# A change to a kernel

A Trainium2 kernel in raw Bass. Each change is traced through the code before it is run; then its result is given, and at the end why.

## The inputs

From the reference program:

~~~python
D_MODEL = 1024
BATCH = 1
SEQ = 256
DEPTH = 2
D_MIX = 2 * D_MODEL
SSD_WIDTH = D_MIX // 2
SSD_HEAD_DIM = 64
SSD_HEADS = SSD_WIDTH // SSD_HEAD_DIM
SSD_GROUPS = 2
SSD_STATE = 64
SSD_CONV = 4
SSD_CHUNK = 128
D_XBC = SSD_WIDTH + 2 * SSD_GROUPS * SSD_STATE
D_SSD_IN = SSD_WIDTH + D_XBC + SSD_HEADS
MLSTM_WIDTH = D_MIX // 4
MLSTM_HEAD_DIM = 128
MLSTM_HEADS = MLSTM_WIDTH // MLSTM_HEAD_DIM
MLSTM_CONV = 4
MLSTM_CHUNK = 128
D_MLSTM_IN = 2 * MLSTM_WIDTH + 2 * MLSTM_HEADS
RWKV_WIDTH = D_MIX // 4
RWKV_HEAD_DIM = 64
RWKV_HEADS = RWKV_WIDTH // RWKV_HEAD_DIM
RWKV_DECAY_RANK = 64
RWKV_AAA_RANK = 64
RWKV_GATE_RANK = 128
D_RWKV_IN = 3 * RWKV_WIDTH + RWKV_DECAY_RANK + RWKV_AAA_RANK + RWKV_GATE_RANK
D_IN = D_SSD_IN + D_MLSTM_IN + D_RWKV_IN
D_FF = 2816
FFN_HALF = 0.5
EPS = 1e-6
RWKV_GN_EPS = 64e-5
_first_inputs = first_inputs
_narrow_inputs = first_inputs
DEPTH_2 = 1
ATTN_WIDTH = D_MODEL // 2
CONV_WIDTH = D_MODEL - ATTN_WIDTH
HEAD_DIM = 64
CONV_K = 3
def setup_inputs(seed=0):
    out = dict(first_inputs(seed))
    for name, value in second_inputs(seed + 1).items():
        if name != "x":
            out[name + "_2"] = value
    return out
def setup_inputs(seed=0):
    import zlib
    import numpy as np
    out = dict(_drawn_inputs(seed))
    spreads = {}
    factors = {}
    for name, (base, spread) in spreads.items():
        noise = np.random.default_rng([zlib.crc32(name.encode()), seed]).standard_normal(out[name].shape)
        drawn = base * np.exp(spread * noise) if base else spread * noise
        out[name] = jnp.asarray(drawn.astype(out[name].dtype))
    for name, factor in factors.items():
        out[name] = (out[name] * factor).astype(out[name].dtype)
    return out
~~~

## The kernel

This version passes the check below. Parts that the changes do not touch are left out, as marked.

~~~python
import collections
from contextlib import ExitStack
import numpy as np
import concourse.bass as bass
from concourse import mybir
F32 = mybir.dt.float32
I32 = mybir.dt.int32
F32R = mybir.dt.float32r
ALU = mybir.AluOpType
ACT = mybir.ActivationFunctionType
AX = mybir.AxisListType
T = 256
# ... lines 13 to 26 left out
    at, out = 0, {}
# ... lines 28 to 49 left out
def in2_at(d, j):
    return 2 * IN2_ORDER.index(2 * d + j // 2) + j % 2
# ... lines 52 to 57 left out
def blocks():
    out = []
    def ffn(f, gu, dn, l):
        for j in range(NF):
            out.append((gu, l, ("pair", j)))
            if f < 4 and j in ada_up(f):
                out.append(("w_ada_2", 0, ("two", 6 * f + ada_up(f).index(j))))
        for n in range(KT):
            out.append((dn, l, ("rows", n, 0)))
            out.append((dn, l, ("rows", n, 1)))
# ... lines 68 to 79 left out
class Signal:
    known = False
    def __init__(self, sem):
        self.sem, self.n, self.at = sem, 0, {}
    def up(self, *event):
        self.n += 1
        if event:
            self.at[event] = self.n
        return self.sem, 1
    def on(self, *event):
        return self.sem, self.at[event] if Signal.known else 1
    def last(self):
        return self.sem, self.n
    def clear(self):
        self.n, self.at = 0, {}
class Blank:
    def wait_ge(self, sem, n):
        return self
    def then_inc(self, sem, n):
        return self
    def matmul(self, *a, **k):
        return self
    def transpose(self, *a, **k):
        return self
    def activation(self, *a, **k):
        return self
    def tensor_tensor(self, *a, **k):
        return self
    def tensor_scalar(self, *a, **k):
        return self
    def scalar_tensor_tensor(self, *a, **k):
        return self
# ... lines 112 to 125 left out
        self.do, self.passed = engine, {}
    def wait_ge(self, sem, n):
        if n > self.passed.get(id(sem), 0):
            self.passed[id(sem)] = n
            self.do.wait_ge(sem, n)
# ... lines 131 to 133 left out
        before = len(out)
        for turn in turns:
            s = turn.split()[0]
            if s != turn and not allowed(turn, done):
                continue
            if done[s] < steps[s] and needs(s, done[s], done):
                out.append(s)
                done[s] += 1
        assert len(out) > before, done
    return out
# ... lines 144 to 159 stand in the diff
    for turn in MIXER_ORDER.split():
        name, _, times = turn.partition("*")
        order.extend([name] * int(times or 1))
    assert collections.Counter(order) == steps, (collections.Counter(order), steps)
    return order
def second_order_of(steps):
    attends = [f"att{j}" for j in range(4)]
    turns = ["proj", "conv", "att0", "att1", "proj", "att2", "att3", "norm0", "first", "norm1"]
    def needs(s, k, done):
        if s == "conv":
            return done["proj"] >= min(2 * in2_at(5, k) + 4, steps["proj"])
        if s in attends:
            j = attends.index(s)
            return done["proj"] >= {0: 2 * in2_at(1, j) + 4, 4: 2 * in2_at(2, j) + 6}.get(k, 0)
        if s == "norm1" and k == 0:
            return done["conv"] == steps["conv"] and done["first"] >= 6
        if s == "norm1" and k == 2:
            return done["first"] == steps["first"]
        if s == "norm0" and k == 0:
            return all(done[n] == steps[n] for n in attends)
        if s == "first":
            return done["proj"] == steps["proj"] and done["norm0"] == steps["norm0"]
        return True
    return in_turns(steps, turns, needs)
def hybrid_kernel(nc, xin, wst, lp, sp2, cst, out):
    ctx = ExitStack()
    with ctx:
# ... lines 187 to 199 left out
        r_pe, r_act, r_dve, r_pool = sig("r_pe"), sig("r_act"), sig("r_dve"), sig("r_pool")
        l_pe, l_act, l_dve = ([sig(f"l_{n}{j}") for j in range(4)] for n in ("pe", "act", "dve"))
# ... lines 202 to 212 left out
        banks = ctx.enter_context(nc.psum_tensor("banks", [128, 8, 512], F32))
        bank = [banks[:, i, :] for i in range(8)]
# ... lines 215 to 227 left out
        X = sb("X", [128, KT, T])
# ... lines 229 to 233 left out
        K64 = sb("K64", [128, 10, 64])
# ... lines 235 to 240 left out
        KP = sb("KP", [128, 80])
        with ExitStack() as part_a:
# ... lines 243 to 245 left out
            LATE = sa("LATE", [128, 16 * T])
# ... lines 247 to 249 left out
            YV = sa("YV", [128, 1344])
            GG = sa("GG", [128, 4, T])
            BC = sa("BC", [128, 2, T])
            GAP = sa("GAP", [128, 640])
            XE = sa("XE", [128, 2048])
            BIG = sa("BIG", [128, 16 * T])
# ... lines 256 to 260 left out
            Y = sa("Y", [128, 16, T])
# ... lines 262 to 297 left out
        def lpc(name, i=0, p=slice(0, 128)):
            return LP[p, LC[name] + i:LC[name] + i + 1]
# ... lines 300 to 405 left out
        def dve_rsqrt(e, signal, src, n, scale, bias, at, event, floor=False):
# ... lines 407 to 497 left out
        i64, lt0 = K64[:, 0, :], K64[:, 9, :]
# ... lines 499 to 633 left out
        def act_ffn(e, f):
# ... lines 635 to 681 left out
            for n in range(KT):
                for h in range(2):
                    if h == 1:
                        src = X2 if f == 4 else X
# ... lines 686 to 835 left out
        us, r_, k_, v_ = tiles(0, 14), tiles(0, 4), tiles(4, 4), tiles(8, 4)
        lw, cu, aa, kn = (late(4 * i) for i in range(4))
        p64 = slice(0, 64)
        rate, mst, scl, w0h, a0h, oka, mid, gf1, m2 = (KP[:, a:b] for a, b in (
# ... lines 840 to 980 left out
                    e.do.activation(TT2[:, i % 3, :], tile_bank(i)[:, 0:T], ACT.Tanh, scale=0.5).then_inc(*p_act.up("first", l, i))
# ... lines 982 to 988 left out
            e.do.tensor_tensor(UP[:, i % 3, 1:T + 1], tile_bank(i)[:, 0:T], ACC[:, :], ALU.mult).then_inc(*p_dve.up("first", l, i))
# ... lines 990 to 1060 left out
        up = UP[:, :, :].rearrange("p n t -> p (n t)")
# ... lines 1062 to 1255 left out
            e.do.tensor_tensor(ex, nmm, cum, ALU.subtract).then_inc(*s_dve.up("rows", l))
# ... lines 1257 to 1334 left out
        yv = YV[:, 0:1024].rearrange("p (n t) -> p n t", t=T)
        ST = YV[:, 1024:1280]
# ... lines 1337 to 1384 left out
        def act_rwkv(e, l):
# ... lines 1386 to 1392 left out
            e.do.activation(gl, gl, ACT.Identity, scale=0.5, bias=halves).then_inc(*r_act.up("gl", l))
            e.wait_ge(*r_dve.on("a0h", l))
            for j in range(4):
                e.wait_ge(*r_pe.on("lora", l, j))
                e.do.activation(lw[:, j, :], bank[2 + j][:, 0:T], ACT.Tanh, scale=0.5, bias=w0h[:, j:j + 1]).then_inc(*r_act.up())
                e.do.activation(aa[:, j, :], bank[2 + j][:, T:2 * T], ACT.Tanh, scale=0.5, bias=a0h[:, j:j + 1]).then_inc(*r_act.up("lora", l, j))
                e.wait_ge(*r_act.last())
                e.do.activation(lw[:, j, :], lw[:, j, :], ACT.Identity, scale=0.5 * LOGW, bias=rates).then_inc(*r_act.up("rate", l, j))
            yield
            for j in range(4):
                e.wait_ge(*r_pe.on("g", l, j))
                e.do.activation(GG[:, j, :], bank[2 + j][:, 0:T], ACT.Copy).then_inc(*r_act.up("g", l, j))
            yield
            for j in range(4):
                e.do.activation(sq_[:, j * T:j * T + T], k_[:, j, :], ACT.Square, scale=lpc("kk", j)).then_inc(*r_act.up("sq", l, j))
            e.do.activation(fl(aa), fl(aa), ACT.Identity, scale=0.5, bias=halves).then_inc(*r_act.up("aa", l))
            yield
            for j in range(4):
                e.do.activation(kn[:, j, :], k_[:, j, :], ACT.Copy, scale=lpc("kk", j)).then_inc(*r_act.up("kn", l, j))
            yield
            for j in range(4):
                e.wait_ge(*r_pe.on("keys", l))
                e.wait_ge(*r_act.last())
                e.do.activation(sq_[:, j * T:j * T + T], aa[:, j, :], ACT.Identity, scale=lpc("ka", j), bias=oka[:, j:j + 1]).then_inc(
# ... lines 1417 to 1421 left out
            e.wait_ge(*r_dve.on("scl", l))
            e.do.activation(scl, scl, ACT.Exp).then_inc(*r_act.up("scl", l))
            for j in range(4):
                e.wait_ge(*r_dve.on("lw", l, j))
                e.do.activation(lw[:, j, :], lw[:, j, :], ACT.Exp).then_inc(*r_act.up("lw", l, j))
                e.do.activation(e1[:, j * T:j * T + T], cu[:, j, :], ACT.Exp).then_inc(*r_act.up())
                e.do.activation(cu[:, j, :], cu[:, j, :], ACT.Exp, scale=-1.0).then_inc(*r_act.up("cu", l, j))
# ... lines 1429 to 1431 left out
        def dve_rwkv(e, l):
# ... lines 1433 to 1436 left out
            for j in range(4):
                e.wait_ge(*r_act.on("rate", l, j))
                e.do.tensor_tensor_scan(cu[:, j, :], BEGINS[:, :], lw[:, j, :], 0.0, ALU.mult, ALU.add).then_inc(*r_dve.up("cu", l))
# ... lines 1440 to 1445 left out
            e.do.tensor_copy(rx_.rearrange("p (n d) -> p n d", d=64), rn.unsqueeze(2).to_broadcast([128, 16, 64])).then_inc(*r_dve.up("rx", l))
            yield
            for j in range(4):
                q = sq_[:, j * T:j * T + T]
                e.wait_ge(*r_act.on("key", l, j))
                e.do.tensor_tensor(k_[:, j, :], k_[:, j, :], q, ALU.mult).then_inc(*r_dve.up())
                e.wait_ge(*r_dve.last())
                e.do.scalar_tensor_tensor(q, r_[:, j, :], lpc("rk", j), k_[:, j, :], ALU.mult, ALU.mult).then_inc(*r_dve.up("rk", l))
            yield
            for j in range(4):
                b = bank[2 + j]
                e.wait_ge(*r_pe.on("bx", l, j))
                e.do.tensor_tensor(Y[:, 12 + j, :], b[:, 0:T], v_[:, j, :], ALU.mult).then_inc(*r_dve.up())
                e.do.tensor_tensor(kn[:, j, :], kn[:, j, :], b[:, T:2 * T], ALU.mult).then_inc(*r_dve.up())
                e.wait_ge(*r_dve.last())
                e.do.tensor_tensor(aa[:, j, :], aa[:, j, :], kn[:, j, :], ALU.mult).then_inc(*r_dve.up("aa", l, j))
                yield
            e.do.tensor_tensor(scl3, cu4[:, :, 0:3, 63], cu4[:, :, 0:3, 31], ALU.subtract).then_inc(*r_dve.up())
            e.wait_ge(*r_dve.last())
            e.do.tensor_tensor(scl3, scl3, cu4[:, :, 1:4, 31], ALU.add).then_inc(*r_dve.up("scl", l))
            e.do.tensor_copy(mid4, cu4[:, :, :, 31]).then_inc(*r_dve.up())
            for j in range(4):
                c4 = cu[:, j, :].rearrange("p (c t) -> p c t", c=4)
                if j == 0:
                    e.wait_ge(*r_dve.last())
                e.do.tensor_tensor(c4, c4, mid[:, 4 * j:4 * j + 4].unsqueeze(2).to_broadcast([128, 4, 64]), ALU.subtract).then_inc(*r_dve.up())
                e.wait_ge(*r_dve.last())
                e.do.tensor_tensor(lw[:, j, :], cu[:, j, :], lw[:, j, :], ALU.subtract).then_inc(*r_dve.up("lw", l, j))
            yield
            for j in range(4):
                e.wait_ge(*r_act.on("lw", l, j))
                e.do.tensor_tensor(kn[:, j, :], kn[:, j, :], lw[:, j, :], ALU.mult).then_inc(*r_dve.up("kn lw", l, j))
                e.wait_ge(*r_act.on("cu", l, j))
                e.do.tensor_tensor(aa[:, j, :], aa[:, j, :], cu[:, j, :], ALU.mult).then_inc(*r_dve.up("aa cu", l, j))
                if j != 2:
                    yield
            e.do.tensor_tensor(fl(k_), fl(k_), fl(cu), ALU.mult).then_inc(*r_dve.up("k", l))
            e.do.tensor_tensor(fl(r_), fl(r_), e1, ALU.mult).then_inc(*r_dve.up("r", l))
# ... lines 1484 to 1486 left out
                    for j in range(3)] + [(RW[:, 768:1536], sq2, RW[:, 1536:1728])]
        vkb = LATE[:, 0:2048].rearrange("p (a j n) -> p a j n", a=2, j=4)
        bk2 = BIG[:, 14 * T:16 * T]
        half = (slice(0, 64), slice(64, 128))
        def level(i):
            return K64[:, 1 + i, :].unsqueeze(1).to_broadcast([128, 4, 64])
        def c4(x):
            return x.rearrange("p (c t) -> p c t", c=4)
        eye4 = i64.unsqueeze(1).to_broadcast([128, 4, 64])
# ... lines 1496 to 1658 stand in the diff
            for j in range(4):
                e.wait_ge(*l_act[j].on("y", l))
                e.do.matmul(bank[2 + j][:, 0:T], cen, yv[:, j, :], start=True, stop=True).then_inc(*r_pe.up("cen", l, j))
            yield
            e.wait_ge(*r_dve.on("lw gg", l, 0))
            for j in range(4):
                e.wait_ge(*r_act.on("squares", l, j))
                for c in range(2):
                    o, s = (c * 4 + j) * 2, j * T + c * 128
# ... lines 1668 to 1679 left out
        def act_fin(e, l):
# ... lines 1681 to 1686 left out
            for j in range(4):
                e.wait_ge(*r_dve.on("y", l, j))
                e.do.activation(y_parts(12 + j)[0], Y[:, 12 + j, :], ACT.Copy).then_inc(*r_act.up("yh", l, 12 + j))
            yield
        def dve_fin(e, l):
            for j in range(4):
                e.wait_ge(*r_act.on("squares", l, j))
                e.do.scalar_tensor_tensor(yv[:, j, :], bank[2 + j][:, 0:T], lpc("lw", j), GG[:, j, :], ALU.mult, ALU.mult).then_inc(
# ... lines 1695 to 1700 left out
            e.do.tensor_copy(frx.rearrange("p (n d) -> p n d", d=64), rn.unsqueeze(2).to_broadcast([128, 16, 64])).then_inc(*r_dve.up("heads rx", l))
            yield
            for j in range(4):
                q, o = yv[:, j, :], Y[:, 12 + j, :]
# ... lines 1705 to 1723 left out
        def pe_ssd(e, l):
            b = bank[7]
            if l == 0:
                e.wait_ge(*in_act.on("lt0"))
            e.wait_ge(*p_dve.on("fourth", l, 19))
            e.wait_ge(*f_dve.on("add", 2 * l, 7))
            for g in range(2):
                for c in range(2):
                    s, pg, o = c * 128, slice(64 * g, 64 * g + 64), (2 * c + g) * 128
# ... lines 1733 to 1796 left out
        def act_ssd(e, l):
            b = bank[7]
            e.wait_ge(*d_pe.on("cb", l))
            e.wait_ge(*p_pe.on("tile", l, 13))
            e.do.activation(MS[:, 0:512], b[:, :], ACT.Copy).then_inc(*d_act.up("cb", l))
            yield
            e.wait_ge(*d_pe.on("bt", l))
            e.do.activation(bt, b[:, 0:128], ACT.Copy).then_inc(*d_act.up("bt", l))
            e.wait_ge(*d_dve.on("dte", l))
            e.do.activation(dte, dte, ACT.Exp).then_inc(*d_act.up("dte", l))
            yield
            for c in range(2):
                yield
                yield
                if c == 0:
                    yield
                    e.wait_ge(*d_pe.on("S0", l))
                    e.do.activation(S0, b[:, :], ACT.Copy).then_inc(*d_act.up("S0", l))
                    yield
                for i in range(4):
                    m4 = m4s[i % 2]
                    e.wait_ge(*d_dve.on("rows", l, c, i))
                    e.do.activation(m4, m4, ACT.Exp).then_inc(*d_act.up("m4", l, c, i))
                    if c:
                        for g in range(2):
                            pg, n = slice(64 * g, 64 * g + 64), 2 * (i % 2)
                            e.do.activation(ces[g][pg, n:n + 2, :], b[pg, 256 * g:256 * g + 256].rearrange("p (h l) -> p h l", h=2), ACT.Exp).then_inc(
                                *d_act.up("ce", l, i))
                    yield
                    yield
            for g in range(2):
                if g:
                    yield
                e.wait_ge(*d_dve.on("gated", l, g))
                e.do.activation((xd, xe)[g].rearrange("p (n t) -> p n t", t=T), Y[:, 4 * g:4 * g + 4, :], ACT.Square).then_inc(*d_act.up("sq", l, g))
            for _ in range(5):
                yield
            for k in range(8):
                e.wait_ge(*d_dve.on("normed", l, k))
                e.do.activation(y_parts(k)[0], Y[:, k, :], ACT.Copy).then_inc(*d_act.up("yh", l, k))
                if k % 2:
                    yield
            yield
        def dve_ssd(e, l):
# ... lines 1841 to 1926 left out
        def act_ahead(e, l):
            e.wait_ge(*d_pe.on("mix", l, 1, 3))
            e.wait_ge(*d_dve.on("mix", l, 1, 3))
            act_high(e, out_turn(l, 0), free=True)
            for _ in range(5):
                yield
            for j in range(4):
                e.wait_ge(*l_pe[j].on("Y", l, 3))
            for n in (1, 2):
                act_high(e, out_turn(l, n), free=True)
            for _ in range(3):
                yield
        def dve_ahead(e, l):
            e.wait_ge(*s_pe.on("out", l, 3))
            e.wait_ge(*s_dve.on("h", l, 3))
            e.wait_ge(*p_dve.on("second", l, 31))
            low_half(e, out_turn(l, 0), 0)
            yield
            low_half(e, out_turn(l, 0), 1)
            for _ in range(4):
                yield
            for j in range(4):
                e.wait_ge(*l_pe[j].on("Y", l, 3))
            dve_low(e, out_turn(l, 1), free=True)
            low_half(e, out_turn(l, 2), 0)
            yield
            low_half(e, out_turn(l, 2), 1)
            yield
            yield
# ... lines 1956 to 1998 left out
                e.do.tensor_tensor(X[:, n, :], bank[n][:, 0:T], X[:, n, :], ALU.add).then_inc(*o_dve.up("add", l, n))
# ... lines 2000 to 2047 left out
                e.wait_ge(*(f_dve.on("add", 3, i) if i < 4 else q_act.on("tile", i - 2 if i >= 6 else i - 4)))
# ... lines 2049 to 2369 left out
        def pe_norm_x2(e, name):
# ... lines 2371 to 2382 left out
            pe_rows(e, b_pe, ("rows", name), bank[7], SM[:, 162:164])
            if name == "mid":
                pe_idle(e, bank[0][:, 0:T], 6)
        def dve_norm_mid(e):
            e.wait_ge(*b_pe.on("sums", "mid"))
            dve_rsqrt(e, b_dve, bank[6][:, 0:2], 2, 1.0 / D, EPS, 160, ("rstd", "mid"))
            e.wait_ge(*b_pe.on("rows", "mid"))
            for k in range(KT):
                e.do.scalar_tensor_tensor(X[:, k, :], X2[:, k, :], g2[:, k:k + 1], bank[7][:, 0:T], ALU.mult, ALU.mult).then_inc(*b_dve.up("normed", k))
# ... lines 2392 to 2396 left out
        def x_low2(e, k):
            e.wait_ge(*b_act.on("xnh2", k))
            e.do.scalar_tensor_tensor(XQL[:, k, 0:T], X[:, k, :], sh2[:, k:k + 1], XQH[:, k, 0:T].bitcast(F32), ALU.add, ALU.subtract).then_inc(
                *b_dve.up("xnl2", k))
        def act_norm_mid(e):
            for k in range(KT):
                e.wait_ge(*b_dve.on("normed", k))
                e.do.activation(XQH[:, k, 0:T], X[:, k, :], ACT.Identity, bias=sh2[:, k:k + 1]).then_inc(*b_act.up("xnh2", k))
                if k % 2:
                    e.do.activation(X[:, k, :], X[:, k, :], ACT.Identity, bias=sh2[:, k:k + 1]).then_inc(*b_act.up("x", k))
            for n in (2, 3):
                act_high(e, turn_of("w_out_2", 0, ("two", n)) + AHEAD)
        def pool_norm_mid(e):
            for k in range(1, KT, 2):
                e.wait_ge(*b_act.on("x", k))
                e.do.tensor_tensor(XQL[:, k, 0:T], X[:, k, :], XQH[:, k, 0:T].bitcast(F32), ALU.subtract).then_inc(*b_pool.up("xnl2", k))
        def dve_norm_end(e):
            e.wait_ge(*b_pe.on("sums", "end"))
            dve_rsqrt(e, b_dve, bank[6][:, 0:2], 2, 1.0 / D, EPS, 160, ("rstd", "end"))
            e.wait_ge(*b_pe.on("rows", "end"))
            for k in range(KT):
                e.do.scalar_tensor_tensor(X[:, k, :], X2[:, k, :], spc("gfin", k), bank[7][:, 0:T], ALU.mult, ALU.mult).then_inc(*b_dve.up("result", k))
        def together(order, parts):
            for name in order:
                if name in parts:
                    next(parts[name], None)
        SECOND = ["proj", "conv", "att0", "att1", "att2", "att3", "norm0", "norm1", "first"]
        def tensor_strands(e, l):
            if l == DEPTH:
                return {"proj": pe_project2(e), "norm0": pe_norm2(e, 0), "norm1": pe_norm2(e, 1), "first": pe_out2_first(e),
# ... lines 2427 to 2446 stand in the diff
            return {"scan": pool_scan(e, l), "fin": pool_fin(e, l), "ssd": pool_ssd(e, l)}
        orders = [None] * (DEPTH + 1)
        def tensor(e):
            pe_begin(e)
            for l in range(DEPTH):
                pe_ffn(e, 2 * l)
                together(orders[l], tensor_strands(e, l))
                pe_out(e, l)
                pe_ffn(e, 2 * l + 1)
# ... lines 2456 to 2498 left out
        def sync(e):
            for half in range(2):
                at = slice(1024 * half, 1024 * half + 1024)
# ... lines 2502 to 2504 left out
                e.do.dma_start(X[:, 4 * half:4 * half + 4, :], xin[:, 4 * half:4 * half + 4, :]).then_inc(s_x[half], 16)
            for i in range(1, len(plan)):
# ... lines 2507 to 2511 left out
                if i in (11, 14):
                    half = (i - 11) // 3
                    p = slice(64 * half, 64 * half + 64)
                    for at, name, n in ((0, "id", 1), (1, "lm", 6), (7, "gs", 1), (8, "gi", 1)):
                        blocks128 = cst[p, CC[name]:CC[name] + 128 * n].rearrange("p (n t) -> p n t", n=n)
                        e.do.dma_start(K64[p, at:at + n, :], blocks128[:, :, 64 * half:64 * half + 64]).then_inc(s_c2, 16)
                if i in (16, 18, 20, 22):
                    quarter = LC["n1"] // 4
                    at = slice((i - 16) // 2 * quarter, (i - 14) // 2 * quarter)
                    e.do.dma_start(LP[:, at], lp[0, :, at]).then_inc(s_lp, 16)
                name, l, what = plan[i]
                if by_tiles(name, what):
                    both = wst[i].rearrange("p (k s t) -> p k s t", k=KT, s=2)
                    for p in range(4):
                        u = 4 * (what[1] - EARLY) + p
                        e.wait_ge(*(p_pe.on("half", l, u - 8) if u >= 8 else freed(place["w_in", l, ("two", EARLY - 3 + u // 4)])))
                        e.do.dma_start(late_weights(ring, l, u).rearrange("p (k t) -> p k t", k=4),
                                       both[:, 4 * (p % 2):4 * (p % 2) + 4, p // 2, :]).then_inc(s_late[u % 8], 16)
                else:
                    if i >= NSLOT:
                        e.wait_ge(*slot_freed(i))
                    n = 11 * 128 if plan[i][2][0] == "rows" else SLOT
# ... lines 2534 to 2540 left out
            for n in range(4):
                e.wait_ge(*b_dve.on("result", 2 * n + 1))
                e.do.dma_start(out[:, 2 * n:2 * n + 2, :], X[:, 2 * n:2 * n + 2, :]).then_inc(s_out, 16)
# ... lines 2544 to 2580 left out
def lay_weights(w):
    plan = blocks()
    out = np.zeros((len(plan), 128, SLOT), np.float32)
    for i, (name, l, what) in enumerate(plan):
        a = w[name][l]
        kind = what[0]
        rows = a.reshape(-1, 128, a.shape[1])
# ... lines 2588 to 2654 left out
    def put(name, v, at=0):
# ... lines 2656 to 2691 left out
~~~

## The check

Each version is built for the chip and then run in the instruction-level simulator with its race detector on. The run must end, and the outputs must be finite and agree with the reference within bounds. A version can fail by a data race, a semaphore race, a deadlock, NaN or inf, wrong values, a read of memory that it has not written, or a refusal by the build. The simulator fills memory that was never written with NaN and refuses most reads of bytes that still belong to an earlier tile.

## Change 1, to the kernel above

~~~diff
--- before.py
+++ after.py
@@ -144,16 +144,13 @@
 MIXER_ORDER = """
 proj*17 scan*2 proj scan proj*11 scan proj*2 scan rwkv scan proj scan rwkv scan proj*3 rwkv scan proj*3 rwkv proj*3
 rwkv*2 scan proj*2 scan rwkv proj scan rwkv proj*2 scan*2 rwkv*2 proj*2 scan ssd proj*3 scan proj scan ssd proj*6 scan
-proj rwkv*3 proj*2 ssd scan rwkv scan proj*2 lane0 scan ssd scan ssd lane2 lane3 proj*2 scan*2 ssd lane0 lane2 lane3
-lane0 lane1 scan ssd proj lane0 lane2 lane1 scan proj ssd lane1 proj ssd lane0 lane1 lane2 lane3 lane1 scan proj scan
-ssd lane1 lane0 lane2 lane0 ssd scan lane2 lane3 lane0 lane1 ssd scan proj ssd proj lane2 lane3 ssd lane0 lane1 lane2
-ssd proj scan proj rwkv scan ssd lane3 lane2 lane1 lane0 scan ssd scan proj*2 ssd lane1 lane2 lane0 lane1 ssd scan
-lane1 lane3 lane2 lane0 lane1 ssd lane0 proj scan ssd proj scan lane2 lane3 scan lane1 ssd proj scan lane0 lane1 scan
-lane2 lane3 lane1 ssd scan proj lane3 lane1 lane2 lane0 lane3 scan lane3 lane2 proj lane1 lane2 proj scan lane3 scan
-lane2 proj ssd lane1 lane0 lane3 ssd lane1 lane0 lane3 scan lane3 lane1 ssd lane0 lane3 proj lane1 scan lane2 lane3
-scan lane0 lane1 ssd lane3 lane2 lane0 lane3 lane2 ssd ahead lane0 ssd lane2 lane3 lane0 ssd lane2 scan lane3 lane2
-ssd lane1 ssd lane0 lane3 lane2 lane0 lane3 lane1 lane2 ahead lane0 lane3 lane1 ssd lane0 lane2 proj ssd scan lane3
-scan proj fin*2 ahead ssd fin ahead*3 fin ahead*2 proj
+proj rwkv*3 proj*2 ssd scan rwkv scan proj*2 duo0*2 scan ssd scan ssd duo1*2 proj*2 scan*2 ssd duo0 duo1 duo0 scan ssd
+proj duo0 duo1 scan proj ssd proj ssd duo0 duo1 scan proj scan ssd duo0 duo1 duo0 ssd scan duo1 duo0 ssd scan proj ssd
+proj duo1 ssd duo0 duo1 ssd proj scan proj rwkv scan ssd duo1 duo0 scan ssd scan proj*2 ssd duo1 duo0 ssd scan duo1
+duo0 ssd duo0 proj scan ssd proj scan duo1 scan ssd proj scan duo0 scan duo1 ssd scan proj duo1 duo0 scan duo1 proj
+duo1 proj scan*2 duo1 proj ssd duo0 ssd duo0 scan ssd duo0 proj scan duo1 scan duo0 ssd duo1 duo0 duo1 ssd ahead duo0
+ssd duo1 duo0 ssd duo1 scan duo1 ssd*2 duo0 duo1 duo0 duo1 ahead duo0 ssd duo0 duo1 proj ssd scan*2 proj fin*2 ahead
+ssd fin ahead*3 fin ahead*2 proj
 """
 def order_of(steps):
     order = []
@@ -1496,163 +1493,241 @@
         def lane_views(j):
             W3, XX, S3 = lane_mem[j]
             return (W3.rearrange("p (m c t) -> p m c t", m=3, c=4), XX, XX[:, 0:256], XX[:, 256:512], W3[:, 0:256], W3[:, 256:512], W3[:, 512:768],
-                    S3[:, 0:64], S3[:, 64:128], S3[:, 128:192], ST[:, 64 * j:64 * j + 64])
+                    S3[:, 0:64], S3[:, 64:128], S3[:, 128:192])
         def key_rows(j, which, c):
             at = 128 * j + 64 * which
             return bk2[:, at:at + 64] if c == 2 else vkb[:, 1, j, 128 * which + 64 * c:128 * which + 64 * c + 64]
-        def each(f):
+        def across(j, p):
+            return half[1 - half.index(p)] if j % 2 else p
+        def state_at(j, c):
+            return GAP[:, 512 + 64 * (j // 2):576 + 64 * (j // 2)] if j % 2 and c % 2 else ST[:, 64 * j:64 * j + 64]
+        def pe_duo(e, l, d):
+            duo = a, b = 2 * d, 2 * d + 1
+            gb, XX, XT, X1, L, Wb, Lm, SA, RH, STs = ({j: lane_views(j)[i] for j in duo} for i in range(10))
+            def both(of, cs=range(4), start=True, stop=True):
+                for c in cs:
+                    for j in duo:
+                        for p in half:
+                            at, x, y = of(j, p, c, slice(64 * c, 64 * c + 64))
+                            m = e.do.matmul(bank[2 + j][across(j, p), at:at + 64], x, y, start=start, stop=stop)
+                            if j == a:
+                                first = m
+                return first, m
+            def alone(j, of, cs=range(4), start=True, stop=True):
+                for c in cs:
+                    for p in half:
+                        at, x, y = of(j, p, c, slice(64 * c, 64 * c + 64))
+                        m = e.do.matmul(bank[2 + j][p, at:at + 64], x, y, start=start, stop=stop)
+                return m
+            def lower(j, p, c, s):
+                return 64 * c, kn[p, j, s], aa[p, j, s]
+            def upper(j, p, c, s):
+                return 256 + 64 * c, aa[p, j, s], kn[p, j, s]
+            for j in duo:
+                e.wait_ge(*r_dve.on("aa cu", l, j))
+            alone(b, lower)
+            alone(b, upper).then_inc(*l_pe[b].up("L", l))
+            alone(a, lower).then_inc(*l_pe[a].up("L", l))
+            yield
+            e.wait_ge(*l_dve[b].on("XT", l))
+            for j in duo:
+                e.wait_ge(*l_act[j].on("L", l))
+            end_a, end_b = both(lambda j, p, c, s: lower(j, p, c, s) if j == b else upper(j, p, c, s))
+            end_a.then_inc(*l_pe[a].up("half", l))
+            end_b.then_inc(*l_pe[b].up("half", l))
+            yield
+            for lev in range(1, 6):
+                for j in duo:
+                    e.wait_ge(*l_dve[j].on("X", l, lev - 1))
+                end_a, end_b = both(lambda j, p, c, s: (64 * c, Lm[j][p, s], XT[j][p, s]))
+                end_a.then_inc(*l_pe[a].up("A", l, lev))
+                end_b.then_inc(*l_pe[b].up("A", l, lev))
+                yield
+                for j in duo:
+                    e.wait_ge(*l_act[j].on("W", l, lev))
+                end_a, end_b = both(lambda j, p, c, s: (64 * c, X1[j][p, s], Wb[j][p, s]))
+                end_b.then_inc(*l_pe[b].up("first B" if lev < 5 else "B", l, lev))
+                if lev < 5:
+                    end_a = alone(a, lambda j, p, c, s: (256 + 64 * c, Wb[j][p, s], X1[j][p, s]))
+                    end_a.then_inc(*l_pe[a].up("B", l, lev))
+                    e.wait_ge(*l_pe[b].on("first B", l, lev))
+                    end_b = alone(b, lambda j, p, c, s: (256 + 64 * c, Wb[j][p, s], X1[j][p, s]))
+                    end_b.then_inc(*l_pe[b].up("B", l, lev))
+                else:
+                    end_a.then_inc(*l_pe[a].up("B", l, lev))
+                yield
+            for j in duo:
+                e.wait_ge(*l_dve[j].on("X", l, 5))
+            e.wait_ge(*r_dve.on("r", l))
+            both(lambda j, p, c, s: (64 * c, v_[p, j, s], i64[p, :]))
+            both(lambda j, p, c, s: (256 + 64 * c, aa[p, j, s], i64[p, :]), range(2))
+            end_a, end_b = both(lambda j, p, c, s: (384 + 64 * c, k_[p, j, s], i64[p, :]), range(2))
+            end_a.then_inc(*l_pe[a].up("rows", l))
+            end_b.then_inc(*l_pe[b].up("rows", l))
+            yield
+            for j in duo:
+                e.wait_ge(*l_act[j].on("rows", l))
+            both(lambda j, p, c, s: (64 * c, k_[p, j, s], kn[p, j, s]))
+            end_a, end_b = both(lambda j, p, c, s: (256 + 64 * c, aa[p, j, s], r_[p, j, s]))
+            end_a.then_inc(*l_pe[a].up("G", l, 0))
+            end_b.then_inc(*l_pe[b].up("G", l, 0))
+            yield
+            for j in duo:
+                e.wait_ge(*l_dve[j].on("G", l, 0))
+            both(lambda j, p, c, s: (64 * c, k_[p, j, s], r_[p, j, s]))
+            both(lambda j, p, c, s: (256, aa[p, j, s], i64[p, :]), (2,))
+            end_a, end_b = both(lambda j, p, c, s: (320, k_[p, j, s], i64[p, :]), (2,))
+            end_a.then_inc(*l_pe[a].up("G", l, 1))
+            end_b.then_inc(*l_pe[b].up("G", l, 1))
+            yield
+            def values(j, p, c, s):
+                return 0, gb[j][p, 0, c, :], vkb[p, 0, j, s]
+            def carried(j, p, c, s):
+                return 0, kn[p, j, s], state_at(j, c)[p, :]
+            def seen(j, p, c, s):
+                return 256 + 64 * c, state_at(j, c)[p, :], r_[p, j, s]
             for c in range(4):
-                for p in half:
-                    m = f(p, slice(64 * c, 64 * c + 64))
-            return m
-        def pe_lane(e, l, j):
-            gb, XX, XT, X1, L, Wb, Lm, SA, RH, STs, st = lane_views(j)
-            b, pe, act, dve = bank[2 + j], l_pe[j], l_act[j], l_dve[j]
-            def product(at, x, y):
-                return each(lambda p, s: e.do.matmul(b[p, at + s.start:at + s.stop], x[p, s], y[p, s], start=True, stop=True))
-            e.wait_ge(*r_dve.on("aa cu", l, j))
-            product(0, kn[:, j, :], aa[:, j, :])
-            product(256, aa[:, j, :], kn[:, j, :]).then_inc(*pe.up("L", l))
+                if c == 0:
+                    for j in duo:
+                        e.wait_ge(*l_act[j].on("bk2", l))
+                    end_a, end_b = both(values, (c,))
+                else:
+                    for j in duo:
+                        e.wait_ge(*l_dve[j].on("ST", l, c))
+                    if c > 1:
+                        e.wait_ge(*l_pe[b].on("Y", l, c - 1))
+                        alone(b, seen, (c - 1,), False, True)
+                    alone(b, carried, (c,), True, False).then_inc(*l_pe[b].up("carried", l, c))
+                    alone(a, values, (c,), True, False)
+                    end_a = alone(a, carried, (c,), False, True)
+                    e.wait_ge(*l_pe[b].on("carried", l, c))
+                    for p in half:
+                        at, x, y = values(b, p, c, slice(64 * c, 64 * c + 64))
+                        end_b = e.do.matmul(bank[2 + b][across(b, p), at:at + 64], x, y, start=False, stop=True)
+                end_a.then_inc(*l_pe[a].up("R", l, c))
+                end_b.then_inc(*l_pe[b].up("R", l, c))
+                yield
+                for j in duo:
+                    e.wait_ge(*l_act[j].on("R", l, c))
+                end_a, end_b = both(lambda j, p, c, s: (64, XT[j][p, s], RH[j][p, :]), (c,))
+                end_a.then_inc(*l_pe[a].up("S", l, c))
+                end_b.then_inc(*l_pe[b].up("S", l, c))
+                yield
+                for j in duo:
+                    e.wait_ge(*l_act[j].on("S", l, c))
+                if c < 3:
+                    both(lambda j, p, c, s: (128, key_rows(j, 0, c)[p, :], SA[j][p, :]), (c,), True, False)
+                    both(lambda j, p, c, s: (128, key_rows(j, 1, c)[p, :], vkb[p, 0, j, s]), (c,), False, True)
+                both(lambda j, p, c, s: (256 + 64 * c, SA[j][p, :], gb[j][p, 1, c, :]), (c,), True, False)
+                end_a, end_b = both(lambda j, p, c, s: (256 + 64 * c, vkb[p, 0, j, s], gb[j][p, 2, c, :]), (c,), False, c == 0)
+                end_b.then_inc(*l_pe[b].up("Y" if c < 3 else "last Y", l, c))
+                if c:
+                    end_a = alone(a, seen, (c,), False, True)
+                end_a.then_inc(*l_pe[a].up("Y", l, c))
+                if c == 3:
+                    e.wait_ge(*l_pe[b].on("last Y", l, c))
+                    alone(b, seen, (c,), False, True).then_inc(*l_pe[b].up("Y", l, c))
+                yield
+        def act_duo(e, l, d):
+            a, b = 2 * d, 2 * d + 1
+            def take(j, src, dst, wait, event, scale=1.0):
+                e.wait_ge(*l_pe[j].on(*wait))
+                e.do.activation(dst, src, ACT.Copy, scale=scale).then_inc(*l_act[j].up(*event))
+            for j in (b, a):
+                take(j, bank[2 + j][:, 0:256], lane_views(j)[4], ("L", l), ("L", l))
+            yield
             yield
             for lev in range(1, 6):
-                e.wait_ge(*dve.on("X", l, lev - 1))
-                product(0, Lm, XT).then_inc(*pe.up("A", l, lev))
-                yield
-                e.wait_ge(*act.on("W", l, lev))
-                m = product(0, X1, Wb)
-                if lev < 5:
-                    m = product(256, Wb, X1)
-                m.then_inc(*pe.up("B", l, lev))
-                yield
-            e.wait_ge(*dve.on("X", l, 5))
-            e.wait_ge(*r_dve.on("r", l))
-            each(lambda p, s: e.do.matmul(b[p, s], v_[p, j, s], i64[p, :], start=True, stop=True))
-            for i, src in enumerate((aa, k_)):
-                for c in range(2):
-                    for p in half:
-                        m = e.do.matmul(b[p, 256 + 128 * i + 64 * c:320 + 128 * i + 64 * c], src[p, j, 64 * c:64 * c + 64], i64[p, :],
-                                        start=True, stop=True)
-            m.then_inc(*pe.up("rows", l))
-            yield
-            e.wait_ge(*act.on("rows", l))
-            product(0, k_[:, j, :], kn[:, j, :])
-            product(256, aa[:, j, :], r_[:, j, :]).then_inc(*pe.up("G", l, 0))
-            yield
-            e.wait_ge(*dve.on("G", l, 0))
-            product(0, k_[:, j, :], r_[:, j, :])
-            for i, src in enumerate((aa, k_)):
-                for p in half:
-                    m = e.do.matmul(b[p, 256 + 64 * i:320 + 64 * i], src[p, j, 128:192], i64[p, :], start=True, stop=True)
-            m.then_inc(*pe.up("G", l, 1))
-            yield
-            e.wait_ge(*act.on("bk2", l))
+                for j in (a, b):
+                    take(j, bank[2 + j][:, 0:256], lane_views(j)[5], ("A", l, lev), ("W", l, lev))
+                yield
+                yield
+            for j in (a, b):
+                take(j, bank[2 + j].rearrange("p (a n) -> p a n", a=2), vkb[:, :, j, :], ("rows", l), ("rows", l))
+            yield
+            yield
+            for j in (a, b):
+                e.wait_ge(*l_dve[j].on("G", l, 1))
+                take(j, bank[2 + j][:, 256:384], bk2[:, 128 * j:128 * j + 128], ("G", l, 1), ("bk2", l))
+            yield
             for c in range(4):
-                s = slice(64 * c, 64 * c + 64)
-                if c:
-                    e.wait_ge(*dve.on("ST", l, c))
-                for p in half:
-                    m = e.do.matmul(b[p, 0:64], gb[p, 0, c, :], vkb[p, 0, j, s], start=True, stop=c == 0)
-                if c:
-                    for p in half:
-                        m = e.do.matmul(b[p, 0:64], kn[p, j, s], st[p, :], start=False, stop=True)
-                m.then_inc(*pe.up("R", l, c))
-                yield
-                e.wait_ge(*act.on("R", l, c))
-                for p in half:
-                    m = e.do.matmul(b[p, 64:128], XT[p, s], RH[p, :], start=True, stop=True)
-                m.then_inc(*pe.up("S", l, c))
-                yield
-                e.wait_ge(*act.on("S", l, c))
-                if c < 3:
-                    for p in half:
-                        e.do.matmul(b[p, 128:192], key_rows(j, 0, c)[p, :], SA[p, :], start=True, stop=False)
-                    for p in half:
-                        e.do.matmul(b[p, 128:192], key_rows(j, 1, c)[p, :], vkb[p, 0, j, s], start=False, stop=True)
-                at = 256 + 64 * c
-                for p in half:
-                    e.do.matmul(b[p, at:at + 64], SA[p, :], gb[p, 1, c, :], start=True, stop=False)
-                for p in half:
-                    m = e.do.matmul(b[p, at:at + 64], vkb[p, 0, j, s], gb[p, 2, c, :], start=False, stop=c == 0)
-                if c:
-                    for p in half:
-                        m = e.do.matmul(b[p, at:at + 64], st[p, :], r_[p, j, s], start=False, stop=True)
-                m.then_inc(*pe.up("Y", l, c))
-                yield
-        def act_lane(e, l, j):
-            gb, XX, XT, X1, L, Wb, Lm, SA, RH, STs, st = lane_views(j)
-            b, pe, act, dve = bank[2 + j], l_pe[j], l_act[j], l_dve[j]
-            e.wait_ge(*pe.on("L", l))
-            e.do.activation(L, b[:, 0:256], ACT.Copy).then_inc(*act.up("L", l))
-            yield
-            for lev in range(1, 6):
-                e.wait_ge(*pe.on("A", l, lev))
-                e.do.activation(Wb, b[:, 0:256], ACT.Copy).then_inc(*act.up("W", l, lev))
-                yield
-                yield
-            e.wait_ge(*pe.on("rows", l))
-            e.do.activation(vkb[:, :, j, :], b.rearrange("p (a n) -> p a n", a=2), ACT.Copy).then_inc(*act.up("rows", l))
-            yield
-            yield
-            e.wait_ge(*dve.on("G", l, 1))
-            e.do.activation(bk2[:, 128 * j:128 * j + 128], b[:, 256:384], ACT.Copy).then_inc(*act.up("bk2", l))
-            yield
-            for c in range(4):
-                e.wait_ge(*pe.on("R", l, c))
-                e.do.activation(RH, b[:, 0:64], ACT.Copy, scale=-1.0).then_inc(*act.up("R", l, c))
-                yield
-                e.wait_ge(*pe.on("S", l, c))
-                e.do.activation(SA, b[:, 64:128], ACT.Copy).then_inc(*act.up("S", l, c))
+                for j in (a, b):
+                    take(j, bank[2 + j][:, 0:64], lane_views(j)[8], ("R", l, c), ("R", l, c), -1.0)
+                yield
+                for j in (a, b):
+                    take(j, bank[2 + j][:, 64:128], lane_views(j)[7], ("S", l, c), ("S", l, c))
                 yield
                 if c == 3:
-                    e.wait_ge(*pe.on("Y", l, 3))
-                    e.do.activation(yv[:, j, :], b[:, 256:512], ACT.Copy).then_inc(*act.up("y", l))
-                yield
-        def dve_lane(e, l, j):
-            gb, XX, XT, X1, L, Wb, Lm, SA, RH, STs, st = lane_views(j)
-            b, pe, act, dve = bank[2 + j], l_pe[j], l_act[j], l_dve[j]
-            e.wait_ge(*act.on("L", l))
-            e.do.tensor_tensor(c4(Wb), c4(L), level(0), ALU.mult).then_inc(*dve.up())
-            e.do.tensor_tensor(c4(XT), c4(b[:, 256:512]), lt0.unsqueeze(1).to_broadcast([128, 4, 64]), ALU.mult).then_inc(*dve.up())
-            e.do.tensor_tensor(c4(Lm), c4(L), level(1), ALU.mult).then_inc(*dve.up())
-            e.wait_ge(*dve.last())
-            e.do.tensor_tensor(c4(X1), eye4, c4(Wb), ALU.subtract).then_inc(*dve.up())
-            e.do.tensor_tensor(c4(XT), eye4, c4(XT), ALU.subtract).then_inc(*dve.up("X", l, 0))
+                    for j in (a, b):
+                        take(j, bank[2 + j][:, 256:512], yv[:, j, :], ("Y", l, 3), ("y", l))
+                yield
+        def dve_duo(e, l, d):
+            a, b = 2 * d, 2 * d + 1
+            gb, XX, XT, X1, L, Wb, Lm, SA, RH, STs = ({j: lane_views(j)[i] for j in (a, b)} for i in range(10))
+            lt4 = lt0.unsqueeze(1).to_broadcast([128, 4, 64])
+            e.wait_ge(*l_act[b].on("L", l))
+            e.do.tensor_tensor(c4(XT[b]), c4(bank[2 + b][:, 256:512]), lt4, ALU.mult).then_inc(*l_dve[b].up("XT", l))
+            e.do.tensor_tensor(c4(Lm[b]), c4(L[b]), level(1), ALU.mult).then_inc(*l_dve[b].up())
+            e.wait_ge(*l_dve[b].last())
+            e.do.tensor_tensor(c4(XT[b]), eye4, c4(XT[b]), ALU.subtract).then_inc(*l_dve[b].up())
+            e.wait_ge(*l_act[a].on("L", l))
+            e.do.tensor_tensor(c4(Wb[a]), c4(L[a]), level(0), ALU.mult).then_inc(*l_dve[a].up())
+            e.do.tensor_tensor(c4(Lm[a]), c4(L[a]), level(1), ALU.mult).then_inc(*l_dve[a].up())
+            e.wait_ge(*l_dve[a].last())
+            e.do.tensor_tensor(c4(X1[a]), eye4, c4(Wb[a]), ALU.subtract).then_inc(*l_dve[a].up())
+            yield
+            e.wait_ge(*l_pe[a].on("half", l))
+            e.do.tensor_tensor(c4(XT[a]), c4(bank[2 + a][:, 256:512]), lt4, ALU.mult).then_inc(*l_dve[a].up())
+            e.wait_ge(*l_pe[b].on("half", l))
+            e.do.tensor_tensor(c4(Wb[b]), c4(bank[2 + b][:, 0:256]), level(0), ALU.mult).then_inc(*l_dve[b].up())
+            e.wait_ge(*l_dve[a].last())
+            e.do.tensor_tensor(c4(XT[a]), eye4, c4(XT[a]), ALU.subtract).then_inc(*l_dve[a].up("X", l, 0))
+            e.wait_ge(*l_dve[b].last())
+            e.do.tensor_tensor(c4(X1[b]), eye4, c4(Wb[b]), ALU.subtract).then_inc(*l_dve[b].up("X", l, 0))
             yield
             for lev in range(1, 6):
                 if lev < 5:
-                    e.wait_ge(*pe.on("A", l, lev))
-                    e.do.tensor_tensor(c4(Lm), c4(L), level(lev + 1), ALU.mult).then_inc(*dve.up())
+                    for j in (a, b):
+                        e.wait_ge(*l_pe[j].on("A", l, lev))
+                        e.do.tensor_tensor(c4(Lm[j]), c4(L[j]), level(lev + 1), ALU.mult).then_inc(*l_dve[j].up())
                 yield
                 w = 512 if lev < 5 else 256
-                e.wait_ge(*pe.on("B", l, lev))
-                e.do.tensor_tensor(XX[:, 0:w], XX[:, 0:w], b[:, 0:w], ALU.subtract).then_inc(*dve.up("X", l, lev))
-                yield
-            yield
-            e.wait_ge(*pe.on("G", l, 0))
+                for j in (a, b):
+                    e.wait_ge(*l_pe[j].on("B", l, lev))
+                    e.do.tensor_tensor(XX[j][:, 0:w], XX[j][:, 0:w], bank[2 + j][:, 0:w], ALU.subtract).then_inc(*l_dve[j].up("X", l, lev))
+                yield
+            yield
             masks = K64[:, 7:9, :].unsqueeze(2).to_broadcast([128, 2, 4, 64])
-            e.do.tensor_tensor(gb[:, 0:2, :, :], b.rearrange("p (m c t) -> p m c t", m=2, c=4), masks, ALU.mult).then_inc(*dve.up("G", l, 0))
-            yield
-            e.wait_ge(*pe.on("G", l, 1))
-            e.do.tensor_tensor(gb[:, 2, :, :], c4(b[:, 0:256]), K64[:, 8, :].unsqueeze(1).to_broadcast([128, 4, 64]), ALU.mult).then_inc(*dve.up("G", l, 1))
+            for j in (a, b):
+                e.wait_ge(*l_pe[j].on("G", l, 0))
+                e.do.tensor_tensor(gb[j][:, 0:2, :, :], bank[2 + j].rearrange("p (m c t) -> p m c t", m=2, c=4), masks, ALU.mult).then_inc(
+                    *l_dve[j].up("G", l, 0))
+            yield
+            for j in (a, b):
+                e.wait_ge(*l_pe[j].on("G", l, 1))
+                e.do.tensor_tensor(gb[j][:, 2, :, :], c4(bank[2 + j][:, 0:256]), K64[:, 8, :].unsqueeze(1).to_broadcast([128, 4, 64]), ALU.mult).then_inc(
+                    *l_dve[j].up("G", l, 1))
             yield
             for c in range(4):
-                at = 3 * j + min(c, 2)
-                decay = scl[:, at:at + 1]
-                if c == 0:
-                    o = Y[:, 12 + j, :]
-                    e.do.scalar_tensor_tensor(o, o, lpc("lb", j), GG[:, j, :], ALU.add, ALU.mult).then_inc(*r_dve.up("lb", l))
-                elif c < 3:
-                    e.wait_ge(*dve.last())
-                    e.do.tensor_scalar(STs, st, decay, None, ALU.mult).then_inc(*dve.up())
+                decay = {j: scl[:, 3 * j + min(c, 2):3 * j + min(c, 2) + 1] for j in (a, b)}
+                for j in (a, b):
+                    if c == 0:
+                        o = Y[:, 12 + j, :]
+                        e.do.scalar_tensor_tensor(o, o, lpc("lb", j), GG[:, j, :], ALU.add, ALU.mult).then_inc(*r_dve.up("lb", l))
+                    elif c < 3:
+                        e.wait_ge(*l_dve[j].last())
+                        e.do.tensor_scalar(STs[j], state_at(j, c), decay[j], None, ALU.mult).then_inc(*l_dve[j].up())
                 yield
                 yield
                 if c < 3:
-                    e.wait_ge(*pe.on("Y", l, c))
-                    if c == 0:
-                        e.do.tensor_scalar(st, b[:, 128:192], decay, None, ALU.mult).then_inc(*dve.up("ST", l, 1))
-                    else:
-                        e.wait_ge(*dve.last())
-                        e.do.scalar_tensor_tensor(st, b[:, 128:192], decay, STs, ALU.mult, ALU.add).then_inc(*dve.up("ST", l, c + 1))
+                    for j in (a, b):
+                        e.wait_ge(*l_pe[j].on("Y", l, c))
+                        if c == 0:
+                            e.do.tensor_scalar(state_at(j, 1), bank[2 + j][:, 128:192], decay[j], None, ALU.mult).then_inc(*l_dve[j].up("ST", l, 1))
+                        else:
+                            e.wait_ge(*l_dve[j].last())
+                            e.do.scalar_tensor_tensor(state_at(j, c + 1), bank[2 + j][:, 128:192], decay[j], STs[j], ALU.mult, ALU.add).then_inc(
+                                *l_dve[j].up("ST", l, c + 1))
                 yield
         fsq, frx = BIG[:, 0:1024], BIG[:, 1024:2048]
         def pe_fin(e, l):
@@ -2427,20 +2502,20 @@
                         **{f"att{j}": pe_attend(e, j) for j in range(4)}}
             return {"proj": pe_proj(e, l), "scan": pe_scan(e, l), "rwkv": pe_rwkv(e, l), "fin": pe_fin(e, l), "ssd": pe_ssd(e, l),
                     "ahead": pe_ahead(e, l),
-                    **{f"lane{j}": pe_lane(e, l, j) for j in range(4)}}
+                    **{f"duo{d}": pe_duo(e, l, d) for d in range(2)}}
         def scalar_strands(e, l):
             if l == DEPTH:
                 return {"proj": act_project2(e), "norm0": act_norm2(e, 0, "gao"), "norm1": act_norm2(e, 1, "gco"),
                         **{f"att{j}": act_attend(e, j) for j in range(4)}}
             return {"proj": act_proj(e, l), "scan": act_scan(e, l), "rwkv": act_rwkv(e, l), "fin": act_fin(e, l),
-                    "ssd": act_ssd(e, l), "ahead": act_ahead(e, l), **{f"lane{j}": act_lane(e, l, j) for j in range(4)}}
+                    "ssd": act_ssd(e, l), "ahead": act_ahead(e, l), **{f"duo{d}": act_duo(e, l, d) for d in range(2)}}
         def vector_strands(e, l):
             if l == DEPTH:
                 return {"proj": dve_project2(e), "conv": dve_conv2(e), "norm0": dve_norm2(e, 0, "gao"), "norm1": dve_norm2(e, 1, "gco"),
                         "first": dve_out2_first(e),
                         **{f"att{j}": dve_attend(e, j) for j in range(4)}}
             return {"proj": dve_proj(e, l), "scan": dve_scan(e, l), "rwkv": dve_rwkv(e, l), "fin": dve_fin(e, l),
-                    "ssd": dve_ssd(e, l), "ahead": dve_ahead(e, l), **{f"lane{j}": dve_lane(e, l, j) for j in range(4)}}
+                    "ssd": dve_ssd(e, l), "ahead": dve_ahead(e, l), **{f"duo{d}": dve_duo(e, l, d) for d in range(2)}}
         def pool_strands(e, l):
             if l == DEPTH:
                 return {"norm0": pool_norm2(e, 0), "norm1": pool_norm2(e, 1)}
~~~

### Trace

1. Hunks in order.
   - `MIXER_ORDER` replaces lane turns by `duo0`/`duo1` turns.
   - `lane_views` drops `st`. `across` and `state_at` are new, and `state_at` brings in `GAP[:, 512:640]`.
   - `pe_duo`, `act_duo` and `dve_duo` replace the lanes on banks 2 to 5, using `l_pe`, `l_act`, `l_dve` and new events "XT", "half", "first B", "carried", "last Y".
   - The strand dictionaries are renamed.

2. Order counts. `order_of` asserts the totals. `pe_duo` yields 1 (L) + 1 (half) + 10 (levels) + 3 (rows, G0, G1) + 12 = 27. `act_duo` gives 2+10+2+1+12 = 27 and `dve_duo` 2+10+1+2+12 = 27. Running totals of duo0 in the new order from the first duo line: 4, 9, 12, 16, 22, 27. For duo1: 3, 7, 12, 16, 21, 27. ssd totals 35 in both orders, and rwkv totals 15 in both. These agree.

3. Halves of the odd head b. Does the swapped output ever meet a natural operand?
   - `alone(b, lower)` and `alone(b, upper)` leave L, XT and Lm natural.
   - The "half" product goes through `both`, so Wb and X1 of b are swapped.
   - A takes Lm and XT (natural) and outputs swapped, so W is swapped.
   - The first B takes X1 and Wb (both swapped) and outputs natural at 0:256, which updates XT. The second, `alone`, keeps swapped at 256:512, which updates X1.
   - Both halves of the subtract on `XX[j][:, 0:w]` therefore match.

4. Chunk stage for b. rows, keys and G come from natural operands through `both`, so vkb, bk2 and gb are swapped. `values` takes gb and vkb (swapped) and lands natural, joining `carried` (kn and state, natural, `alone`). RH is natural. S takes XT and RH and gives SA swapped. The state product takes swapped keys, SA and v and lands natural. Y takes SA and gb swapped and lands natural, and `seen` adds state and r_ natural. Every lhsT/rhs pair shares a half. yv is natural as before.

5. Row tiles into one bank and quadrant. The Trainium skill's PSUM page says TensorE writes from different row tiles of one tiling mode into one bank × quadrant collide. For b, `both` maps row half p to the other column half and `alone` maps p to p. Each switch is checked:
   - L to half: `l_act` "L" plus `l_dve` "XT".
   - first B to second B: `e.wait_ge(*l_pe[b].on("first B", l, lev))`.
   - second B to the next A: "X".
   - Y(c-1) to `seen`: "Y", c-1 when c>1. At c=1, "ST" 1 follows Y 0.
   - `carried` to `values`: "carried".
   - final Y to `seen`: "last Y".
   
   Head a always maps p to p. Inside `both`, a and b use different banks, so no pair is left unguarded.

6. Accumulation bits. `start=True` clears the whole bank × quadrant, so does a clear fall between Y(c) of b and its late `seen`? At c=1, Y opens column 320 with True and v adds. The next PE writes into that bank are at c=2, where `alone(b, seen, (1,), False, True)` comes before `carried` with start=True. The same order holds at c=3 for `seen(2)`, and `seen(3)` directly follows Y(3). Chunk 0 has no state and stops at c==0. For R of b, `carried` clears and `values` adds with False. For a, `values` clears and `carried` adds. The sums are complete. The Vector read of 128:192 while b's 256+64c group awaits its last term touches other columns.

7. State buffers. `seen(c-1)` for b runs after ST(c) has been written. For b, state 1 is in GAP, 2 in ST and 3 in GAP. Writing state 2 leaves GAP for `seen(1)`. Writing state 3 to GAP waits on "Y" 2, whose matmul follows `seen(1)` on PE, where matmuls complete in program order. `seen(3)` reads GAP with no later write inside the duo. Head a keeps ST, since its `seen` precedes its "Y". Every state is written before it is read: ("ST", l, 1) is awaited at c=1.

8. Does anything else hold `GAP[:, 512:640]`? Indices end at 576 for head 1 and 640 for head 3, inside the 640 columns. The other users of GAP, and `lane_mem` for lanes 0 to 2, lie in left-out lines, so this cannot be settled here.

9. Reads against PE writes. At L, Vector waits `l_act[b]` "L" before reading bank b, and PE waits for both. At half, Vector reads bank a after "half" of a while PE writes only bank b, and the next A waits "X" 0 of both. At B, Vector may read bank a while PE writes bank b. G0, G1, bk2, R, S and ST each gate the next write for both heads, and Scalar's bk2 read waits `l_dve` "G", 1 first. These orderings hold by bank.

10. Same-engine reads after writes on Vector. XT[b] is reread after `l_dve[b].last()`, Wb[a] is read for X1[a] after `l_dve[a].last()`, XT[a] after a's last and Wb[b] for X1[b] after b's last. The XX update is ordered through PE's wait on the previous X. STs is read after last(). The "X", 0 counts include the Lm and X1 increments of the same semaphore. All are covered.

11. Hang. PE step 2 needs "XT" from Vector step 1, which needs only Scalar's "L" of b, and Scalar serves b first. Scalar step 15 waits on Vector step 15, which waits on PE alone. PE rows (step 13) needs r_dve "r", issued in the fifteenth rwkv turn if just one yield follows it. That turn comes after duo0's tenth and duo1's ninth. "aa cu" is issued in earlier rwkv turns, as the step count of the printed yields indicates. The self waits name already issued matmuls. No cycle appears.

12. Operand legality. The new matmuls have K=64, M=64, with starts 0 or 64 and row and column halves differing. The skill takes the row tile from the inputs and the column tile from the output, each at 0/32/64/96, so (0,64) and (64,0) are legal. fp32 outputs of 64 columns stay in one bank. No new Vector operation takes two PSUM inputs.

13. Weighing. No fault follows from the printed lines. The riskiest new access is b's mixed row-tile accumulation, closed by the "carried", "Y" and "last Y" waits. The remaining doubt is the unseen ownership of `GAP[:, 512:640]`. The forecast is that the version passes.

Verdict before the run: it passes the check (chance of passing: 77 in 100).

### Result

The version passed the check.

## Why change 1 passed

A near version failed with a data race:

~~~text
PsumBankConflict: PSUM bank conflict (core 0): Activation READ(banks) and the earlier DVE READ(banks) both use PSUM bank 3, partitions 0-31, and nothing orders them: the earlier instruction is DVE instruction #445 and engine Activation is only synchronized with DVE instructions through #441.
Prior Instruction I-17354 : DVE TensorTensor wait:S[l_pe1]>=1 out=[dt.float32@RV_set+2304:[[4608, 128], [1, 256]]] in=[dt.float32@banks_set+1792:[[4096, 128], [1, 256]], dt.float32@K64_set+576:[[640, 128], [0, 4], [1, 64]]] op=AluOpType.mult  update:S[l_dve1]++1
[cut]
~~~

From that version to this one:

~~~diff
--- before.py
+++ after.py
@@ -1666,7 +1666,6 @@
             gb, XX, XT, X1, L, Wb, Lm, SA, RH, STs = ({j: lane_views(j)[i] for j in (a, b)} for i in range(10))
             lt4 = lt0.unsqueeze(1).to_broadcast([128, 4, 64])
-            e.wait_ge(*l_pe[b].on("L", l))
+            e.wait_ge(*l_act[b].on("L", l))
             e.do.tensor_tensor(c4(XT[b]), c4(bank[2 + b][:, 256:512]), lt4, ALU.mult).then_inc(*l_dve[b].up("XT", l))
-            e.wait_ge(*l_act[b].on("L", l))
             e.do.tensor_tensor(c4(Lm[b]), c4(L[b]), level(1), ALU.mult).then_inc(*l_dve[b].up())
             e.wait_ge(*l_dve[b].last())
~~~

The easiest place to break is the first read of head b's bank. `alone(b, upper).then_inc(*l_pe[b].up("L", l))` releases Scalar, which copies `bank[2 + j][:, 0:256]`, while Vector's XT multiply needs columns 256:512 of the same bank. Both cover all partitions, and the PSUM page counts read against read on one bank × quadrant as a collision, disjoint columns included.

The near version let Vector start on `l_pe[b].on("L", l)`, the increment that also frees Scalar. Its message shows this: the DVE TensorTensor waits on `S[l_pe1]>=1`, reads `banks_set+1792` (3·512+256, so bank 3 from column 256) and updates `l_dve1`. That is the `XT[b]` multiply of duo 0. The Activation partner is cut; it is likely the "L" copy of `bank[3][:, 0:256]`.

In this version `e.wait_ge(*l_act[b].on("L", l))` stands before that multiply, so Vector reads after Scalar's copy completes. Head a's XT read waits for "half", which PE issues only after both `l_act` "L" events. The old `dve_lane` likewise opened with `e.wait_ge(*act.on("L", l))`.

PE's changes of row tile in bank b are kept apart by the waits on "XT", "first B", "X", "ST", "Y", "carried" and "last Y".

On a chip. No chip run of this version is shown, and a pass in the simulator leaves that open.

The trace in hindsight. The forecast was right. Step 9 holds the deciding line, that Vector waits for `l_act[b]` "L" before reading bank b. It files this under reads against PE writes and never names Scalar's read of the same bank as the danger there; step 13 ranks the mixed row tiles first instead. Recounted: 27 turns for each duo on each engine, 35 ssd turns and 15 rwkv turns in both orders, and the fifteenth rwkv turn, where the trace places "r", coming after duo0's tenth and duo1's ninth turn. Step 8 rested on left-out lines. The pass settles in the simulator that nothing else disturbs `GAP[:, 512:640]` while the odd heads' state is there.

To carry over. When strands are merged and one PE increment releases both Scalar and Vector, check that their reads of one PSUM bank are ordered with each other, even at disjoint columns, and not only with PE's writes.
